# A change to a kernel

A Trainium2 kernel in raw Bass. Each change is traced through the code before it is run; then its result is given, and at the end why.

## The inputs

From the reference program:

~~~python
D_MODEL = 1024
BATCH = 1
SEQ = 256
DEPTH = 2
N_MIXERS = 3
D_PLE = 256
NORM_EPS = 1e-6
Q_BLOCK = 128
NEG_INF = -1e30
MLA_HEADS = 16
MLA_Q_RANK = 384
MLA_KV_RANK = 256
MLA_NOPE = 64
MLA_ROPE = 32
MLA_V = 64
ROPE_THETA = 10000.0
DIL_PATTERNS = ((128, 1), (512, 4), (2048, 16))
DIL_GROUPS = len(DIL_PATTERNS)
DIL_HEADS = 16
DIL_HEAD_DIM = 64
REL_BUCKETS = 32
REL_MAX_DIST = 2048
FOX_HEADS = 16
FOX_HEAD_DIM = 64
D_FF = -(-8 * D_MODEL // (3 * 256)) * 256
HEAD_DIM = 64
N_MIX_HEADS = D_MODEL // HEAD_DIM
CONV_WIDTH = D_MODEL // 4
CONV_GROUPS = CONV_WIDTH // HEAD_DIM
RET_HEADS = (N_MIX_HEADS - CONV_GROUPS) // 2
MOBA_HEADS = N_MIX_HEADS - CONV_GROUPS - RET_HEADS
RET_WIDTH = RET_HEADS * HEAD_DIM
MOBA_WIDTH = MOBA_HEADS * HEAD_DIM
IN_COLS = 4 * RET_WIDTH + 3 * MOBA_WIDTH + 3 * CONV_WIDTH
CONV_K = 3
RET_CHUNK = 128
MOBA_BLOCK = 256
MOBA_TOPK = 3
MOBA_Q_CHUNK = 16
REL_MAX_DIST_2 = 128
ROPE_BASE = 10000.0
DN_ALPHA = (2.0 * DEPTH) ** 0.25
def setup_inputs(seed=0):
    out = dict(first_inputs(seed))
    for name, value in second_inputs(seed + 1).items():
        if name != "x":
            out[name + "_2"] = value
    return out
def setup_inputs(seed=0):
    import zlib
    import numpy as np
    out = dict(_drawn_inputs(seed))
    spreads = {}
    factors = {'rel_bias_2': 4.709}
    for name, (base, spread) in spreads.items():
        noise = np.random.default_rng([zlib.crc32(name.encode()), seed]).standard_normal(out[name].shape)
        drawn = base * np.exp(spread * noise) if base else spread * noise
        out[name] = jnp.asarray(drawn.astype(out[name].dtype))
    for name, factor in factors.items():
        out[name] = (out[name] * factor).astype(out[name].dtype)
    return out
~~~

## The kernel

This version passes the check below. Parts that the changes do not touch are left out, as marked.

~~~python
from contextlib import ExitStack, contextmanager
import math
import numpy as np
import concourse.bass as bass
from concourse import mybir
F32 = mybir.dt.float32
F32R = mybir.dt.float32r
I32 = mybir.dt.int32
BF16 = mybir.dt.bfloat16
ALU = mybir.AluOpType
ACT = mybir.ActivationFunctionType
AX = mybir.AxisListType
P = 128
SEQ = 256
TB = SEQ // P
D = 1024
KT = D // P
D_FF = 2816
FT = D_FF // P
BANK = 512
# ... lines 21 to 29 left out
MLA_GROUP = 4
MLA_STEPS = 16 // MLA_GROUP
DIL = ((128, 1), (512, 4), (2048, 16))
NG = len(DIL)
PAIRS = 8
HD = 64
RH = 6
RW = RH * HD
BUCKETS = 32
CAUSAL_W = P + 2 * P
SPAN = 3 * P
# ... lines 41 to 45 left out
PROJ_N, FFN_OUT_N = KT // 2, FT // 2
TAIL1 = PROJ_N + FT + FFN_OUT_N + PROJ_N + 1
TAIL2 = PROJ_N + FT + FFN_OUT_N
MIX2_WIDTHS = (W,) * 9 + (3 * 384, 3 * 384, 2 * 384) + (W,) * 3
STAGES = (
# ... lines 51 to 53 left out
    ("w_dil", PAIRS, DIL_WIDTHS),
# ... lines 55 to 64 left out
C_MLA = 3
C_TAIL0 = C_MLA + MLA_STEPS * 3
C_DIL = C_TAIL0 + TAIL1
C_TAIL1 = C_DIL + PAIRS * 6
C_L2 = C_TAIL1 + TAIL1
C_L3 = C_L2 + len(MIX2_WIDTHS) + TAIL2
FIRST = (C_TAIL0, C_TAIL1, C_L2 + len(MIX2_WIDTHS), C_L3 + len(MIX2_WIDTHS))
C_WO = FIRST
C_IN = tuple(c + PROJ_N for c in FIRST)
C_OUT = tuple(c + FT for c in C_IN)
C_GATE = tuple(c + FFN_OUT_N for c in C_OUT[:2])
C_PROJ = tuple(c + PROJ_N for c in C_GATE)
# ... lines 77 to 85 left out
           T_PLE1: (2, 3, 4, 5), T_MIX3: (2, 3, 6, 7), T_MIX2: (0, 1, 2, 3),
           T_FFN2: (4, 5, 2, 3), T_FFN3: (4, 5, 2, 3),
           T_RET2: (6, 7), T_RET3: (6, 7)}
Y_AT = {("wo", 0): (3, 5), ("wo", 1): (0, 3), ("out", 0): (0, 6), ("out", 1): (0, 6), ("out", 2): (0, 4), ("out", 3): (0, 4)}
PAIRS_AT = ((4, 5), (6, 7), (2, 3))
ROWS_AT = {T_FFN0: ((3, 4, 7), (5, 6, 0)), T_DIL: ((4, 5), (6, 7)), T_FFN1: ((0, 1, 5), (4, 3, 0)),
           T_FFN2: ((0, 1, 6, 7), (4, 5, 0, 1)), T_FFN3: ((0, 1, 6, 7), (4, 5, 0, 1))}
# ... lines 93 to 98 stand in the diff
BIAS_AT = ((5, 0), (6, 0), (7, 0), (7, 32))
GAINED = (T_MLA, T_MLA_C, T_FFN0, T_DIL, T_FFN1)
YS = (("wo", 0), ("out", 0), ("proj", 0), ("wo", 1), ("out", 1), ("proj", 1), ("wo", 2), ("out", 2), ("wo", 3), ("out", 3))
def turn_at(t):
    return TURN_AT.get(t, (4, 5, 6, 7))
def turn_parts(t, tb):
    for k in range(TURN_HALVES[t]):
        b = tb * TURN_HALVES[t] + k
        yield b, turn_at(t)[b], range(4 * k, min(4 * k + 4, TURN_TILES[t]))
def y_at(name, l):
    return Y_AT.get((name, l), (0, 2))
def y_chunk(name, l):
    return {"wo": lambda: C_WO[l] + PROJ_N, "out": lambda: C_OUT[l] + FFN_OUT_N, "proj": lambda: C_PROJ[l] + 1}[name]() - 1
# ... lines 112 to 115 left out
def build(nc, x, pT, positions, inv_freq, gain_fm, gain_rows, onehot, rel_table, rel_table_2, causal, decay,
          ret_cos, ret_sin, ffn_conv, mix_conv, identity, weights, out):
    heads_all = NG * 16 + RH
# ... lines 119 to 121 left out
    with ctx:
        def sb(name, shape, dt=F32, at=ctx):
            return at.enter_context(nc.sbuf_tensor(name, shape, dt))
# ... lines 125 to 138 left out
        ident = sb("ident", [P, P])
# ... lines 140 to 143 left out
        rcos = sb("rcos", [P, TB, HD // 2])
        rsin = sb("rsin", [P, TB, HD // 2])
# ... lines 146 to 158 left out
        nmax = sb("nmax", [P, 2 * RH])
        rsum = sb("rsum", [P, 2 * RH])
        rinv = sb("rinv", [P, 2 * RH])
        rsum_q = sb("rsum_q", [P, 2, MLA_GROUP])
        rinv_q = sb("rinv_q", [P, 2, MLA_GROUP])
# ... lines 164 to 170 left out
        with ExitStack() as part:
            oneh = sb("oneh", [BUCKETS + 1, NG + 1, SPAN], F32, part)
            brow = sb("brow", [32 + RH, NG + 1, SPAN], F32, part)
# ... lines 174 to 180 left out
            qT = sb("qT", [MLA_HD, MLA_GROUP, SEQ], F32, part)
            kT = sb("kT", [MLA_HD, MLA_GROUP, SEQ], F32, part)
            prob0 = sb("prob0", [P, MLA_GROUP * CAUSAL_W], F32, part)
            probT0 = sb("probT0", [P, MLA_GROUP * 3, P], F32, part)
            over0 = sb("over0", [P, BANK], F32, part)
            table = sb("table", [BUCKETS + 1, heads_all], F32, part)
        with ExitStack() as part:
# ... lines 188 to 194 stand in the diff
        with ExitStack() as part:
            ret = sb("ret", [P, TB, 4 * RW], F32, part)
            rqk = sb("rqk", [P, RH, SEQ], F32, part)
            sc2 = sb("sc2", [P, RH, CAUSAL_W], F32, part)
            dec = sb("dec", [P, RH, CAUSAL_W], F32, part)
            mqk = sb("mqk", [P, RH // 2, 2, SEQ], F32, part)
            mvr = sb("mvr", [P, TB, RH, HD], F32, part)
# ... lines 202 to 208 left out
        psum = ctx.enter_context(nc.psum_tensor("psum", [P, 8, BANK], F32))
        flat = psum[:, :, :].rearrange("p b n -> p (b n)")
# ... lines 211 to 213 left out
        def y_rows(y, tb):
            return flat[:, y_at(*y)[tb] * BANK:y_at(*y)[tb] * BANK + D]
# ... lines 216 to 239 left out
        dbias_in = [sem("dbias0_in"), sem("dbias1_in")]
# ... lines 241 to 284 left out
        dqk_copied = sem("dqk_copied")
        d_copied = sem("d_copied")
        d_scored = sem("d_scored")
        d_maxed = sem("d_maxed")
        d_exped = sem("d_exped")
        d_inverted = sem("d_inverted")
        d_scaled = sem("d_scaled")
        d_turned = sem("d_turned")
        d_pt = sem("d_pt")
# ... lines 294 to 320 left out
        dve_step = sem("dve_step")
# ... lines 322 to 324 left out
        def _(sp):
            def load_x(tb):
                sp.dma_start(h[:, tb, :], x[tb * P:(tb + 1) * P, :]).then_inc(x_in[tb], 16)
            def stream(name, i, u, c):
# ... lines 329 to 332 left out
                src = weights[name][i, :, off:off + width]
                sp.dma_start(raw[:, c % SLOTS, 0:width], src).then_inc(landed[c % SLOTS], 16)
# ... lines 335 to 338 left out
            sp.dma_start(ident[:, :], identity).then_inc(ident_in, 16)
# ... lines 340 to 345 left out
            for dst, src in ((inv_f[:, :], inv_freq), (pos_i[:, :], positions), (mask[:, :], causal),
                             (fconv[:, :, :, :], ffn_conv), (mconv[:, :, :, :], mix_conv),
                             (rcos[:, :, :], ret_cos), (rsin[:, :, :], ret_sin)):
                sp.dma_start(dst, src).then_inc(const_in, 16)
# ... lines 350 to 352 left out
            sp.dma_start(table[0:BUCKETS, 0:NG * 16], rel_table).then_inc(bias_src_in, 16)
            sp.dma_start(table[0:BUCKETS, NG * 16:], rel_table_2).then_inc(bias_src_in, 16)
# ... lines 355 to 379 left out
        def _(pe):
            def mm(dst, lhsT, rhs, start, stop):
                return nc.tensor.matmul(dst, lhsT, rhs, start=start, stop=stop)
# ... lines 383 to 409 left out
            def begin(t, cs, cols, part):
                last = len(cs) - 1
# ... lines 412 to 470 left out
            def wide_chunk(c, m, n, lhs, at, down=False, second=lambda: None):
                hi, lo = chunk(c + m, D)
                for tb in range(TB):
                    if tb == 1:
                        second()
                    ins = wide_block(tb, m, hi, lo, n, lhs, at, down)
                ins.then_inc(chunk_used, 1)
            def wide_block(tb, m, hi, lo, n, lhs, at, down=False, midway=None):
                tok = slice(tb * P, (tb + 1) * P)
                dst = [psum[:, at[tb] + nb, :] for nb in range(2)]
                col = [slice(nb * BANK, (nb + 1) * BANK) for nb in range(2)]
# ... lines 482 to 513 left out
            def turn_tiles(t, tb, src, wait=False):
# ... lines 515 to 526 left out
            def ffn(l):
# ... lines 528 to 541 left out
                for m in range(FFN_OUT_N - HOLD):
                    pe.wait_ge(hidden_ready, l * FT + 2 * m + 2)
                    wide_chunk(C_OUT[l], m, FFN_OUT_N, (ht_hi, ht_lo), y_at("out", l),
                               second=(lambda: pe.wait_ge(hidden_ready, l * FT + FT - 2)) if m == 0 else lambda: None)
                pe.wait_ge(hidden_ready, l * FT + FT)
                wide_end(C_OUT[l], FFN_OUT_N, (ht_hi, ht_lo), y_at("out", l), (T_PLE0, T_PLE1, T_MIX3, None)[l], l >= 2)
            ot = (ot_hi, ot_lo)
            def wo(l, m):
                wide_chunk(C_WO[l], m, PROJ_N, ot, y_at("wo", l), l >= 2)
# ... lines 551 to 553 left out
            def ple(l, t, then):
# ... lines 555 to 561 left out
                wide_block(0, 3, *gate3, PROJ_N, xt, gate_at).then_inc(gate0_ready, 1)
                pe.wait_ge(p_ready, l + 1)
                proj = chunk(C_PROJ[l], D)
                wide_block(0, 0, *proj, 1, ot, proj_at).then_inc(y0_ready, 1)
                wide_block(1, 3, *gate3, PROJ_N, xt, gate_at).then_inc(chunk_used, 1)
                turn_block(then, 0)
                wide_block(1, 0, *proj, 1, ot, proj_at).then_inc(chunk_used, 1)
            def piece(k):
                return lambda kt: pe.wait_ge(piece_lo, 1 + max(p for p, (c, _, _, first) in enumerate(PIECES) if c == k and first <= kt))
# ... lines 571 to 590 left out
            def bias(g):
                n, (bank, at) = 16 if g < NG else RH, BIAS_AT[g]
                mm(psum[at:at + n, bank, 0:SPAN], table[:, 16 * g:16 * g + n], oneh[:, g, :], True, True).then_inc(bias_made, 1)
# ... lines 594 to 611 left out
            def mla_turn(step):
                pe.wait_ge(roped, step + 1)
                for n, qk in enumerate((q_rows, k_rows)):
                    if n == 1:
                        pe.wait_ge(heads_copied, step + 1)
                    for hh in range(MLA_GROUP):
                        for tb in range(TB):
                            bank, off = 3 + 2 * n + hh // 2, (hh % 2) * SEQ + tb * P
                            ins = nc.tensor.transpose(psum[0:MLA_HD, bank, off:off + P], qk[:, tb, hh, :], ident[:, :])
                ins.then_inc(qk_turned, 1)
            def mla_scores(step, first=False):
# ... lines 623 to 626 left out
                for hh in range(MLA_GROUP):
                    mm(psum[:, 0, hh * P:(hh + 1) * P], qT[:, hh, 0:P], kT[:, hh, 0:P], True, True)
                    ins = mm(flat[:, BANK + hh * SEQ:BANK + (hh + 1) * SEQ], qT[:, hh, P:SEQ], kT[:, hh, :], True, True)
                ins.then_inc(scored, 1)
            def spread(bank, off, qb, head0):
                for hh in range(2):
                    rows = slice(64 * hh, 64 * hh + 64)
                    inverse = rinv_q[:, qb, head0 + hh:head0 + hh + 1]
                    ins = mm(psum[rows, bank, off:off + P], inverse.to_broadcast([P, HD]), ident[:, :], True, True)
                return ins
            def mla_probs(step):
                pe.wait_ge(exped, 2 * step + 2)
                for j in range(3 * MLA_GROUP):
                    ins = nc.tensor.transpose(flat[:, j * P:(j + 1) * P], prob0[:, j * P:(j + 1) * P], ident[:, :])
                ins.then_inc(p_turned, 1)
            def mla_sum(step, bank_free):
                pe.wait_ge(pt_ready, step + 1)
                pe.wait_ge(sums_inverted, step + 1)
                for j in range(MLA_GROUP // 2):
                    for qb in range(2):
                        ins = spread(0, j * SEQ + qb * P, qb, 2 * j)
# ... lines 648 to 650 left out
                for hh in range(MLA_GROUP):
                    rows = slice(64 * (hh % 2), 64 * (hh % 2) + 64)
                    off = (hh // 2) * SEQ
                    far = MLA_GROUP + 2 * hh
                    mm(psum[rows, 7, off:off + P], v_rows[:, step % 2, 0, hh, :], probT0[:, hh, :], True, True)
                    mm(psum[rows, 7, off + P:off + SEQ], v_rows[:, step % 2, 0, hh, :], probT0[:, far, :], True, False)
                    ins = mm(psum[rows, 7, off + P:off + SEQ], v_rows[:, step % 2, 1, hh, :], probT0[:, far + 1, :], False, True)
# ... lines 658 to 660 left out
            bias(2)
            bias(3)
# ... lines 663 to 666 left out
            mla_sum(0, lambda: pe.wait_ge(brow_out, NG + 1))
# ... lines 668 to 673 left out
            last = MLA_STEPS - 1
            mla_scores(last)
            pe.wait_ge(ot_ready, 1)
            wo(0, 0)
# ... lines 678 to 680 left out
            mla_probs(last)
# ... lines 682 to 684 left out
            mla_sum(last, lambda: None)
            wo1(1).then_inc(chunk_used, 1)
            pe.wait_ge(ot_ready, last + 1)
            wo3 = wo_part(0, 3)
            wo3(0).then_inc(y0_ready, 1)
            wo2(1).then_inc(chunk_used, 1)
            wo3(1, lambda: turn_block(T_FFN0, 0)).then_inc(chunk_used, 1)
# ... lines 692 to 697 stand in the diff
                    pe.wait_ge(dqk_copied, NG * pair)
# ... lines 699 to 724 stand in the diff
                pe.wait_ge(d_copied, pair + 1)
                if pair > 0:
                    pe.wait_ge(d_ready, pair)
                pe.wait_ge(d_inverted, 2 * pair + 2)
                for qb in range(2):
                    spread(2, SEQ + qb * P, qb, 0)
                for g in range(NG):
                    for hh in range(2):
                        rows = slice(64 * hh, 64 * hh + 64)
                        mm(psum[rows, 2, 0:P], dv[:, par, 0, g, hh, :], probT1[:, hh, g, :], g == 0, g == NG - 1)
                for g in range(NG):
                    for kb in range(2):
                        for hh in range(2):
                            rows = slice(64 * hh, 64 * hh + 64)
                            ins = mm(psum[rows, 2, P:SEQ], dv[:, par, kb, g, hh, :], probT1[:, hh, NG + 2 * g + kb, :],
                                     g == 0 and kb == 0, g == NG - 1 and kb == 1)
# ... lines 741 to 757 stand in the diff
                d_values(n, 0)
# ... lines 759 to 779 stand in the diff
            wo2(1).then_inc(chunk_used, 1)
            wo3(1, lambda: turn_block(T_FFN1, 0)).then_inc(chunk_used, 1)
            ffn(1)
            ple(1, T_PLE1, T_MIX2)
            for l in (2, 3):
                n = l - 2
# ... lines 786 to 812 left out
                for f in range(RH):
                    for tb in range(TB):
                        off = 2 * BANK + f * SEQ + tb * P
                        ins = nc.tensor.transpose(flat[:, off:off + P], ret[:, tb, f * P:(f + 1) * P], ident[:, :])
# ... lines 817 to 821 left out
                for hh in range(RH):
                    rows = slice(64 * (hh % 2), 64 * (hh % 2) + 64)
                    q, k = mqk[rows, hh // 2, 0, :], mqk[rows, hh // 2, 1, :]
                    mm(logits[:, hh, near], q[:, 0:P], k[:, 0:P], True, True)
                    ins = mm(logits[:, hh, far], q[:, P:SEQ], k, True, True)
# ... lines 827 to 830 left out
                for hh in range(RH):
                    rows = slice(64 * (hh % 2), 64 * (hh % 2) + 64)
                    q, k = rqk[rows, hh // 2, :], rqk[rows, 3 + hh // 2, :]
                    mm(logits[:, hh, near], k[:, P:SEQ], q[:, P:SEQ], True, True)
                    ins = mm(logits[:, hh, far], k[:, 0:P], q, True, True)
# ... lines 836 to 838 left out
                for hh in range(RH):
                    o = slice(hh * HD, (hh + 1) * HD)
                    v = [ret[:, tb, 2 * RW + hh * HD:2 * RW + (hh + 1) * HD] for tb in range(TB)]
                    mm(psum[:, 2, o], dec[:, hh, far][:, 0:P], v[0], True, True)
                    mm(psum[:, 3, o], dec[:, hh, far][:, P:SEQ], v[0], True, False)
                    ins = mm(psum[:, 3, o], dec[:, hh, near], v[1], False, True)
                ins.then_inc(ret_summed, 1)
                pe.wait_ge(m_probs, n + 1)
                for j in range(3 * RH):
# ... lines 848 to 850 left out
                    ins = nc.tensor.transpose(flat[:, off:off + P], sc2[:, j // 3, (j % 3) * P:(j % 3 + 1) * P], ident[:, :])
# ... lines 852 to 855 left out
                for hh in range(RH):
                    rows = slice(64 * (hh % 2), 64 * (hh % 2) + 64)
# ... lines 858 to 867 left out
                wide_block(1, 0, *wo0, PROJ_N, ot, y_at("wo", l), True).then_inc(chunk_used, 1)
# ... lines 869 to 878 left out
        def _(act):
# ... lines 880 to 884 left out
            begun = [C_MLA]
            def ahead(c, lead=2):
# ... lines 887 to 889 left out
            def turn_hi_block(t, dst, tb):
                tok = slice(tb * P, (tb + 1) * P)
                for b, at, kts in turn_parts(t, tb):
                    act.wait_ge(turned, BANKS_BEFORE[t] + b + 1)
                    for n, kt in enumerate(kts):
                        src = psum[:, at, n * P:(n + 1) * P]
# ... lines 896 to 906 left out
            def y_squares(y, tb):
# ... lines 908 to 911 left out
                rows = y_rows(y, tb)
                for half in range(2):
                    squares(tb, rows[:, half * BANK:(half + 1) * BANK], 2 * tb + half, at=half * BANK).then_inc(squared, 1)
# ... lines 915 to 940 left out
            def ffn(l):
# ... lines 942 to 962 left out
                last = C_OUT[l] + FFN_OUT_N - 1
# ... lines 964 to 1056 left out
            def mla_exp(step):
                for qb in range(2):
                    act.wait_ge(maxed, 2 * step + qb + 1)
                    for hh in range(MLA_GROUP):
                        part = (slice(hh * P, (hh + 1) * P) if qb == 0
                                else slice(MLA_GROUP * P + hh * SEQ, MLA_GROUP * P + (hh + 1) * SEQ))
                        m = qb * MLA_GROUP + hh
                        ins = nc.scalar.activation(prob0[:, part], prob0[:, part], ACT.Exp, bias=nmax[:, m:m + 1],
                                                   accum_out=rsum_q[:, qb, hh:hh + 1])
                    ins.then_inc(exped, 1)
            def mla_pT(step):
                act.wait_ge(p_turned, step + 1)
                nc.scalar.activation(probT0[:, :, :].rearrange("p j q -> p (j q)"), flat[:, 0:3 * BANK],
# ... lines 1070 to 1078 left out
            ahead(C_MLA + 2)
            act.wait_ge(brow_out, NG + 1)
            for g in range(NG + 1):
                n = 16 if g < NG else RH
# ... lines 1083 to 1087 left out
            ahead(C_MLA + 5)
            mla_out(0)
            act.wait_ge(rows_stored, 16 * (NG + 1))
            toeplitz = bass.AP(tensor=bias_rows.tensor, offset=P - 1, ap=[[SPAN, heads_all], [-1, P], [1, 2 * P]])
            act.dma_start(bias_tiles, toeplitz).then_inc(tiles_stored, 16)
            for step in range(1, MLA_STEPS - 1):
# ... lines 1094 to 1096 left out
                ahead(C_MLA + 3 * step + 5)
                mla_out(step)
            last = MLA_STEPS - 1
            ahead(C_WO[0])
            mla_exp(last)
            ahead(C_WO[0] + 1)
            mla_pT(last)
            ahead(C_WO[0] + 1, LEAD)
            mla_out(last)
            ahead(C_WO[0] + 2, LEAD)
            border(T_FFN0, ("wo", 0), C_WO[0] + 3, True)
# ... lines 1108 to 1111 left out
            def load_dbias(pair, slot):
                of_head = bias_tiles[0:NG * 16, :, :].rearrange("(g r) q k -> r q g k", g=NG)
                for hh in range(2):
                    src = of_head[pair * 2 + hh]
                    act.dma_start(dbias[:, slot, hh, 0:3 * P].rearrange("p (g k) -> p g k", g=NG),
                                  src[:, :, P:]).then_inc(dbias_in[slot], 16)
                    act.dma_start(dbias[:, slot, hh, 3 * P:].rearrange("p (g k) -> p g k", g=NG),
                                  src).then_inc(dbias_in[slot], 16)
            def d_chunk(u, pair):
                ahead(C_DIL + 6 * pair + u)
            def d_copy(pair):
                par = pair % 2
                act.wait_ge(chunk_used, C_DIL + 6 * pair + 6)
                for tb in range(TB):
                    ins = nc.scalar.activation(dv[:, par, tb].rearrange("p g h d -> p (g h d)"), psum[:, 3 + tb, 0:3 * P],
                                               ACT.Copy, scale=rstd[:, tb:tb + 1])
                ins.then_inc(d_copied, 1)
# ... lines 1129 to 1135 stand in the diff
                nc.scalar.activation(probT1[:, hh].rearrange("p j q -> p (j q)"),
                                     flat[:, 5 * BANK:5 * BANK + 9 * P], ACT.Copy).then_inc(d_pt, 1)
            def d_out(pair):
                act.wait_ge(d_scaled, pair + 1)
                nc.scalar.activation(ot_hi[:, pair, :], psum[:, 2, 0:SEQ], ACT.Copy).then_inc(d_hi, 1)
            def d_step(pair):
# ... lines 1142 to 1156 stand in the diff
            load_dbias(0, 0)
            for u in range(6):
                d_chunk(u, 0)
            act.wait_ge(r_ready, 3)
            d_copy(0)
# ... lines 1162 to 1172 stand in the diff
            ahead(C_WO[1] + 2, LEAD)
            border(T_FFN1, ("wo", 1), C_WO[1] + 3, True)
            load_gain(4, 0)
            ffn(1)
            ple(1, T_MIX2)
            load_gain(5, 1)
            for l in (2, 3):
# ... lines 1180 to 1182 left out
                m_src = bias_tiles[NG * 16:, :, :].rearrange("h q k -> q h k")
# ... lines 1184 to 1186 left out
                for b in range(3):
                    ahead(c + 2 * b, LEAD - 1)
                    ahead(c + 2 * b + 1, LEAD - 1)
                    act.wait_ge(chunk_used, c + 2 * b + 2)
                    split = 3 * RW - 2 * BANK
                    for tb in range(TB):
                        src = psum[:, b % 2 + 2 * tb, :]
                        if b < 2:
                            ins = nc.scalar.activation(ret[:, tb, b * BANK:(b + 1) * BANK], src, ACT.Copy)
                        else:
                            nc.scalar.activation(ret[:, tb, 2 * BANK:3 * RW], src[:, 0:split], ACT.Copy)
                            ins = nc.scalar.activation(ret[:, tb, 3 * RW:], src[:, split:], ACT.Silu)
                    ins.then_inc(ret_copied, 1)
                for b in range(3):
                    ahead(c + 6 + b, LEAD - 1)
# ... lines 1202 to 1204 left out
                ahead(c + 9, LEAD - 1)
                act.wait_ge(ret_turned, n + 1)
                nc.scalar.activation(rqk[:, :, :].rearrange("p f t -> p (f t)"), flat[:, 2 * BANK:2 * BANK + RH * SEQ],
                                     ACT.Copy).then_inc(rqk_ready, 1)
                ahead(c + 10, LEAD - 1)
                ahead(c + 11, LEAD - 1)
# ... lines 1211 to 1214 left out
                ahead(c + 12, LEAD - 1)
                act.wait_ge(m_maxed, n + 1)
                for m in range(2 * RH):
                    part = sc2[:, m % RH, near if m < RH else far]
                    ins = nc.scalar.activation(part, part, ACT.Exp, bias=nmax[:, m:m + 1], accum_out=rsum[:, m:m + 1])
                ins.then_inc(m_exped, 1)
                ahead(c + 13, LEAD - 1)
# ... lines 1222 to 1225 left out
                nc.scalar.activation(probT2[:, 0:16, :].rearrange("p j q -> p (j q)"), flat[:, 4 * BANK:],
# ... lines 1227 to 1229 left out
                ahead(c + 14, LEAD)
# ... lines 1231 to 1233 left out
                nc.scalar.activation(ot_hi[:, 3:6, :].rearrange("p j t -> p (j t)"), flat[:, 4 * BANK:4 * BANK + 3 * SEQ],
                                     ACT.Copy).then_inc(m_hi, 1)
                ahead(C_WO[l], LEAD)
                for tb in range(TB):
                    turn_hi_block((T_RET2, T_RET3)[n], ot_hi, tb)
                for m in range(1, PROJ_N - 1):
                    ahead(C_WO[l] + m, LEAD)
                border(T_FFN[l], None, C_WO[l] + PROJ_N - 1, False)
                ffn(l)
        @block.vector
        def _(dve):
            v = nc.vector
            steps = [0, None, 0]
            def step(ins):
                steps[0] += 1
                ins.then_inc(dve_step, 1)
                dve.wait_ge(dve_step, steps[0] if steps[1] is None else steps[0] + steps[1] * steps[2])
# ... lines 1251 to 1303 left out
            def add_rms_y(y, slot, load, t):
                dve.wait_ge(g_in[slot], 16 * load)
                for tb in range(TB):
                    y_ready(y, tb)
                    rows = y_rows(y, tb)
# ... lines 1309 to 1320 left out
                    for half in range(2):
                        cols = slice(half * BANK, (half + 1) * BANK)
                        v.scalar_tensor_tensor(h[:, tb, cols], rows[:, cols], rstd[:, 2 + tb:3 + tb], h[:, tb, cols],
                                               ALU.mult, ALU.add).then_inc(rows_ready, 1)
# ... lines 1325 to 1348 left out
            def ffn(l):
                t = T_FFN[l]
                held = BEGUN[t]
                def tile(u, i):
# ... lines 1353 to 1366 left out
                    else:
# ... lines 1368 to 1372 left out
                        v.scalar_tensor_tensor(s[:, 2:], g[:, 0:SEQ - 2], cw[0], s[:, 2:], ALU.mult,
                                               ALU.add).then_inc(conv_ready, 1)
# ... lines 1375 to 1391 left out
            def ple(l, then):
                for tb in range(TB):
                    dve.wait_ge(sig_ready, TB * l + tb + 1)
                    y_ready(("proj", l), tb)
                    rows = flat[:, (4 + 2 * tb) * BANK:(6 + 2 * tb) * BANK]
                    for half in range(2):
                        cols = slice(half * BANK, (half + 1) * BANK)
                        step(v.tensor_tensor(rows[:, cols], rows[:, cols], t1[:, tb, cols], ALU.mult))
                        v.tensor_tensor(h[:, tb, cols], rows[:, cols], h[:, tb, cols], ALU.add).then_inc(rows_ready, 1)
                    turn_lo_block(then, xt_hi, xt_lo, tb)
            def layer_norm(y, load, t=None):
                for tb in range(TB):
                    y_ready(y, tb)
                    rows = y_rows(y, tb)
# ... lines 1406 to 1417 left out
                    for half in range(2):
                        cols = slice(half * BANK, (half + 1) * BANK)
                        v.scalar_tensor_tensor(h[:, tb, cols], rows[:, cols], rstd[:, tb:tb + 1], gbuf[:, 1, cols],
                                               ALU.mult, ALU.add).then_inc(rows_ready, 1)
# ... lines 1422 to 1454 left out
            v.tensor_scalar(ang[:, 1], size, -1.0, math.pi / 2, ALU.mult, ALU.add).then_inc(ang_ready, 1)
# ... lines 1456 to 1459 left out
            step(v.tensor_scalar(a, stat[:, 0:2 * TB], RMS_EPS, None, ALU.add))
            step(rsqrt_begin([(a, y, half, w)]))
            for n in range(3):
                step(v.tensor_tensor(w, y, y, ALU.mult))
                step(v.tensor_tensor(w, w, half, ALU.mult))
                ins = v.scalar_tensor_tensor(y, w, 1.5, y, ALU.add, ALU.mult)
# ... lines 1466 to 1481 left out
            def mla_kT(at):
                dve.wait_ge(qk_turned, at + 1)
                v.tensor_copy(kT[:, :, :].rearrange("p h t -> p (h t)"), flat[0:MLA_HD, 5 * BANK:7 * BANK]).then_inc(k_ready, 1)
            def mla_softmax(at):
                dve.wait_ge(scored, at + 1)
                parts = ((near4, psum[:, 0, :], mask[:, 0:P], P), (far4, flat[:, BANK:3 * BANK], mask[:, P:], SEQ))
                of = lambda tile, qb: tile[:, qb * MLA_GROUP:(qb + 1) * MLA_GROUP]
                for qb, (part, src, msk, k) in enumerate(parts):
                    step(v.scalar_tensor_tensor(by_head(prob0[:, part], k), by_head(src, k), MLA_HD ** -0.5,
                                                msk.unsqueeze(1).to_broadcast([P, MLA_GROUP, k]), ALU.mult, ALU.add))
                    v.tensor_reduce(of(nmax, qb), by_head(prob0[:, part], k), AX.X, ALU.max, negate=True).then_inc(maxed, 1)
                dve.wait_ge(exped, 2 * at + 2)
                v.reciprocal(rinv_q[:, :, :], rsum_q[:, :, :]).then_inc(sums_inverted, 1)
# ... lines 1495 to 1516 left out
            add_rms_y(("wo", 0), 0, 1, T_FFN0)
# ... lines 1518 to 1522 left out
            rms_r()
            r_rows(rb_dil, 2, T_DIL)
            def d_qk(u, par, pair, begun=False):
                if begun:
                    dve.wait_ge(rows_turned, BEGUN_BEFORE[T_DIL] + u + 1)
                else:
# ... lines 1529 to 1563 stand in the diff
            ffn(1)
            add_rms_y(("out", 1), 1, 2, T_PLE1)
            ple(1, T_MIX2)
            for l in (2, 3):
                n = l - 2
                c = C_MIX[l]
                for part in range(2):
                    dve.wait_ge(ret_copied, 3 * n + 1 + part)
                    qk = ret[:, :, part * RW:(part + 1) * RW].rearrange("p b (h d) -> p b h d", d=HD)
                    shape = [P, TB, RH, HD // 2]
                    size = TB * RH * HD // 2
                    tmp = [t1[:, :, :].rearrange("p b f -> p (b f)")[:, k * size:(k + 1) * size]
                           .rearrange("p (b h d) -> p b h d", b=TB, h=RH) for k in range(4)]
                    ins = rotate(qk[:, :, :, 0:HD // 2], qk[:, :, :, HD // 2:],
# ... lines 1578 to 1583 left out
                step(v.scalar_tensor_tensor(sc2[:, :, :], logits, HD ** -0.5, mbias[:, :, :], ALU.mult, ALU.add))
                v.tensor_reduce(nmax[:, 0:RH], sc2[:, :, near], AX.X, ALU.max, negate=True)
                v.tensor_reduce(nmax[:, RH:], sc2[:, :, far], AX.X, ALU.max, negate=True).then_inc(m_maxed, 1)
# ... lines 1587 to 1590 left out
                step(v.reciprocal(rinv[:, :], rsum[:, :]))
# ... lines 1592 to 1599 left out
                for k, op in ((2, None), (1, 1), (0, 2)):
                    for f in range(2):
                        if op is None:
                            ins = v.tensor_scalar(acc[:, f, :], prod[:, f, :], mconv[:, n, f, k:k + 1], None, ALU.mult)
                        else:
                            ins = v.scalar_tensor_tensor(acc[:, f, op:], prod[:, f, 0:SEQ - op], mconv[:, n, f, k:k + 1],
                                                         acc[:, f, op:], ALU.mult, ALU.add)
# ... lines 1607 to 1612 left out
                per_head = lambda a: a.rearrange("p b (h d) -> p b h d", d=HD)
                pairs = lambda s: s.rearrange("p (b h) -> p b h", b=TB)
                wide = lambda s: pairs(s).unsqueeze(3).to_broadcast([P, TB, RH, HD])
                step(v.tensor_reduce(pairs(mean12[:, :]), per_head(o_rows), AX.X, ALU.add))
                v.scalar_tensor_tensor(per_head(o_rows), wide(mean12[:, :]), -1.0 / HD, per_head(o_rows),
                                       ALU.mult, ALU.add).then_inc(ret_centered, 1)
                dve.wait_ge(ret_squared, n + 1)
                spread, w, root = [ret_stats[:, k, :] for k in range(3)]
                step(v.tensor_reduce(pairs(spread), per_head(sq), AX.X, ALU.add))
                step(v.tensor_scalar(spread, spread, 1.0 / HD, LN_EPS, ALU.mult, ALU.add))
                v.tensor_scalar(nhalf[:, :], spread, -0.5, None, ALU.mult)
                step(v.tensor_scalar(w.bitcast(I32), spread.bitcast(I32), 1, None, ALU.logical_shift_right))
                for y in (root, rstd[:, :]):
                    ins = v.tensor_scalar(y.bitcast(I32), w.bitcast(I32), -1, 0x5F3759DF, ALU.mult, ALU.add)
                step(ins)
                for _ in range(3):
                    step(v.tensor_tensor(w, root, rstd[:, :], ALU.mult))
                    step(v.tensor_tensor(w, w, nhalf[:, :], ALU.mult))
                    for y in (root, rstd[:, :]):
                        ins = v.scalar_tensor_tensor(y, w, 1.5, rstd[:, :], ALU.add, ALU.mult)
# ... lines 1633 to 1651 left out
def bucket_rows():
    d = (2 * P - 1 - np.arange(SPAN)).astype(np.int64)
    rows = np.zeros((BUCKETS + 1, NG + 1, SPAN), np.float32)
# ... lines 1655 to 1666 left out
        rows[bucket[valid], g, np.nonzero(valid)[0]] = 1.0
        rows[BUCKETS, g, ~valid] = NEG
    return rows
def constants():
# ... lines 1671 to 1679 left out
    rows = lambda t: np.ascontiguousarray(t.astype(np.float32).reshape(TB, P, HD // 2).transpose(1, 0, 2))
# ... lines 1681 to 1695 left out
def paired(w, n, left, right, step=P):
# ... lines 1697 to 1719 left out
        at = lambda g, kind: (3 * g + kind) * D + i * P
# ... lines 1721 to 1766 left out
~~~

## The check

Each version is built for the chip and then run in the instruction-level simulator with its race detector on. The run must end, and the outputs must be finite and agree with the reference within bounds. A version can fail by a data race, a semaphore race, a deadlock, NaN or inf, wrong values, a read of memory that it has not written, or a refusal by the build. The simulator fills memory that was never written with NaN and refuses most reads of bytes that still belong to an earlier tile.

## Change 1, to the kernel above

~~~diff
--- before.py
+++ after.py
@@ -93,6 +93,7 @@
 TURNED_AT = {T_FFN0: (1, 2, 3), T_DIL: (0, 1), T_FFN1: (2, 3, 0), T_FFN2: (2, 3, 0, 1), T_FFN3: (2, 3, 0, 1)}
 BEGUN = {t: len(at[0]) for t, at in ROWS_AT.items()}
 BEGUN_BEFORE = {t: sum(BEGUN[u] for u in ROWS_AT if u < t) for t in ROWS_AT}
+D_NEAR, D_FAR = (1, 5), (3, 6)
 PAIRED = tuple(FT - BEGUN[t] for t in T_FFN)
 FIRST_OF = {T_FFN0: C_IN[0], T_DIL: C_DIL, T_FFN1: C_IN[1], T_FFN2: C_IN[2], T_FFN3: C_IN[3]}
 R_AT = {T_FFN0: 7, T_DIL: 5, T_FFN1: 1}
@@ -188,7 +189,7 @@
             dqk = sb("dqk", [P, 2, NG, 2, SEQ], F32, part)
             dv = sb("dv", [P, 2, TB, NG, 2, HD], F32, part)
             dbias = sb("dbias", [P, 2, 2, 3 * NG * P], F32, part)
-            prob1 = sb("prob1", [P, 3 * NG * P], F32, part)
+            prob1 = sb("prob1", [P, 2, 3 * NG * P], F32, part)
             probT1 = sb("probT1", [P, 2, 3 * NG, P], F32, part)
             rb_dil = sb("rb_dil", [P, SEQ], F32, part)
             over1 = sb("over1", [P, SEQ], F32, part)
@@ -692,6 +693,8 @@
             ffn(0)
             ple(0, T_PLE0, T_DIL)
             def d_tiles(u, pair):
+                if u == 1 and pair > 0:
+                    pe.wait_ge(d_maxed, 4 * pair - 3)
                 if u == 2:
                     pe.wait_ge(dqk_copied, NG * pair + 1)
                 else:
@@ -699,26 +702,37 @@
                 tiles_product(C_DIL + 6 * pair + u, u % 2)
             def d_values(n, pair):
                 if n == 0 and pair > 0:
-                    pe.wait_ge(d_copied, pair)
+                    pe.wait_ge(d_maxed, 4 * pair - 2)
                 kts = (range(0, 3), range(3, 6), range(6, 8))[n]
                 rows_product(C_DIL + 6 * pair + 3 + n, 3 * P, kts, xt, [psum[:, 3, 0:3 * P], psum[:, 4, 0:3 * P]],
                              n == 0, n == 2)
-            def d_scores(pair, par, hh):
-                if hh == 0:
-                    pe.wait_ge(dqk_copied, NG * (pair + 1))
-                else:
-                    pe.wait_ge(d_pt, 2 * pair + 1)
-                rows = slice(64 * hh, 64 * hh + 64)
+            def d_near(hh, g):
+                return psum[:, D_NEAR[hh], g * P:(g + 1) * P]
+            def d_far(hh, g):
+                at = D_FAR[hh] * BANK + g * SEQ
+                return flat[:, at:at + SEQ]
+            def d_scores(pair, par):
+                pe.wait_ge(dqk_copied, NG * (pair + 1))
+                pe.wait_ge(d_copied, pair + 1)
+                if pair > 0:
+                    pe.wait_ge(d_pt, 2 * pair)
+                qk = [dqk[64 * hh:64 * hh + 64, par] for hh in range(2)]
                 for g in range(NG):
-                    q, k = dqk[rows, par, g, 0, :], dqk[rows, par, g, 1, :]
-                    mm(psum[:, 5, g * P:(g + 1) * P], q[:, 0:P], k[:, 0:P], True, True)
-                    ins = mm(flat[:, 6 * BANK + g * SEQ:6 * BANK + (g + 1) * SEQ], q[:, P:SEQ], k[:, :], True, True)
+                    for hh in range(2):
+                        mm(d_far(hh, g), qk[hh][:, g, 0, P:SEQ], qk[hh][:, g, 1, :], True, True)
+                for g in range(NG):
+                    for hh in range(2):
+                        ins = mm(d_near(hh, g), qk[hh][:, g, 0, 0:P], qk[hh][:, g, 1, 0:P], True, True)
                 ins.then_inc(d_scored, 1)
             def d_turn(pair, hh):
                 pe.wait_ge(d_exped, 4 * pair + 2 * hh + 2)
+                if hh == 0:
+                    pe.wait_ge(d_maxed, 4 * pair + 4)
+                else:
+                    pe.wait_ge(d_pt, 2 * pair + 1)
                 for j in range(3 * NG):
                     ins = nc.tensor.transpose(flat[:, 5 * BANK + j * P:5 * BANK + (j + 1) * P],
-                                              prob1[:, j * P:(j + 1) * P], ident[:, :])
+                                              prob1[:, hh, j * P:(j + 1) * P], ident[:, :])
                 ins.then_inc(d_turned, 1)
             def d_values_sum(pair, par):
                 pe.wait_ge(d_pt, 2 * pair + 2)
@@ -741,17 +755,15 @@
                 ins.then_inc(d_summed, 1)
             def d_step(pair):
                 par, nxt = pair % 2, pair + 1
-                d_scores(pair, par, 0)
+                d_scores(pair, par)
                 d_tiles(0, nxt)
+                d_tiles(1, nxt)
                 d_turn(pair, 0)
-                d_tiles(1, nxt)
-                d_scores(pair, par, 1)
                 d_tiles(2, nxt)
                 d_turn(pair, 1)
-                d_values(0, nxt)
+                for n in range(3):
+                    d_values(n, nxt)
                 d_values_sum(pair, par)
-                d_values(1, nxt)
-                d_values(2, nxt)
             begin_tiles(T_DIL, C_DIL, lambda: turn_r(3, T_DIL))
             d_tiles(2, 0)
             for n in range(3):
@@ -759,21 +771,20 @@
             for pair in range(PAIRS - 1):
                 d_step(pair)
             last = PAIRS - 1
-            d_scores(last, 1, 0)
+            d_scores(last, 1)
             pe.wait_ge(d_ready, 2)
-            pe.wait_ge(d_copied, PAIRS)
-            wo(1, 0)
+            pe.wait_ge(d_maxed, 4 * last + 1)
+            wide_chunk(C_WO[1], 0, PROJ_N, ot, y_at("wo", 1), second=lambda: pe.wait_ge(d_maxed, 4 * last + 2))
             d_turn(last, 0)
             pe.wait_ge(d_ready, 4)
             wo1 = wo_part(1, 1)
             wo1(0)
-            d_scores(last, 1, 1)
+            d_turn(last, 1)
             pe.wait_ge(d_ready, 6)
             wo2 = wo_part(1, 2)
             wo2(0)
-            d_turn(last, 1)
+            d_values_sum(last, 1)
             wo1(1).then_inc(chunk_used, 1)
-            d_values_sum(last, 1)
             pe.wait_ge(d_ready, PAIRS)
             wo3 = wo_part(1, 3)
             wo3(0).then_inc(y0_ready, 1)
@@ -1129,7 +1140,8 @@
             def d_exp(pair, hh):
                 for qb, part in enumerate((slice(0, 3 * P), slice(3 * P, 9 * P))):
                     act.wait_ge(d_maxed, 4 * pair + 2 * hh + qb + 1)
-                    nc.scalar.activation(prob1[:, part], prob1[:, part], ACT.Exp, bias=nmax[:, qb:qb + 1],
+                    col = 2 * hh + qb
+                    nc.scalar.activation(prob1[:, hh, part], prob1[:, hh, part], ACT.Exp, bias=nmax[:, col:col + 1],
                                          accum_out=rsum_q[:, qb, hh:hh + 1]).then_inc(d_exped, 1)
             def d_pcopy(pair, hh):
                 act.wait_ge(d_turned, 2 * pair + hh + 1)
@@ -1142,15 +1154,16 @@
                 nxt = pair + 1
                 load_dbias(nxt, nxt % 2)
                 d_chunk(0, nxt)
+                if pair > 0:
+                    d_out(pair - 1)
                 d_exp(pair, 0)
                 d_chunk(1, nxt)
+                d_exp(pair, 1)
+                d_chunk(2, nxt)
                 d_pcopy(pair, 0)
-                d_chunk(2, nxt)
-                d_exp(pair, 1)
                 d_chunk(3, nxt)
                 d_pcopy(pair, 1)
                 d_chunk(4, nxt)
-                d_out(pair)
                 d_chunk(5, nxt)
                 d_copy(nxt)
             act.wait_ge(tiles_stored, 16)
@@ -1162,11 +1175,12 @@
             for pair in range(PAIRS - 1):
                 d_step(pair)
             last = PAIRS - 1
+            d_out(last - 1)
             d_exp(last, 0)
             ahead(C_WO[1])
+            d_exp(last, 1)
             d_pcopy(last, 0)
             ahead(C_WO[1] + 1)
-            d_exp(last, 1)
             d_pcopy(last, 1)
             ahead(C_WO[1] + 1, LEAD)
             d_out(last)
@@ -1529,35 +1543,49 @@
                     dve.wait_ge(chunk_used, C_DIL + 6 * pair + u + 1)
                 v.tensor_tensor(dqk[:, par, u], psum[:, u % 2, :].rearrange("p (a t) -> p a t", a=2),
                                 rb_dil[:, :].unsqueeze(1).to_broadcast([P, 2, SEQ]), ALU.mult).then_inc(dqk_copied, 1)
-            def d_step(pair, par, loads, ahead=True):
-                dve.wait_ge(dbias_in[par], 16 * 4 * loads)
-                for hh in range(2):
-                    bias = dbias[:, par, hh, :]
-                    dve.wait_ge(d_scored, 2 * pair + hh + 1)
-                    parts = ((slice(0, 3 * P), psum[:, 5, 0:3 * P]),
-                             (slice(3 * P, 9 * P), flat[:, 6 * BANK:6 * BANK + 6 * P]))
-                    for qb, (part, src) in enumerate(parts):
-                        step(v.scalar_tensor_tensor(prob1[:, part], src, HD ** -0.5, bias[:, part], ALU.mult, ALU.add))
-                        v.tensor_reduce(nmax[:, qb:qb + 1], prob1[:, part], AX.X, ALU.max, negate=True).then_inc(d_maxed, 1)
-                    dve.wait_ge(d_exped, 4 * pair + 2 * hh + 2)
-                    v.reciprocal(rinv_q[:, :, hh:hh + 1], rsum_q[:, :, hh:hh + 1]).then_inc(d_inverted, 1)
-                    if ahead:
-                        for u in ((0, 1), (2,))[hh]:
-                            d_qk(u, 1 - par, pair + 1)
+            def d_scale(pair):
                 dve.wait_ge(d_summed, pair + 1)
                 step(v.tensor_copy(over1[:, :], psum[:, 2, SEQ:2 * SEQ]))
                 v.tensor_tensor(psum[:, 2, 0:SEQ], psum[:, 2, 0:SEQ], over1[:, :], ALU.mult).then_inc(d_scaled, 1)
+            def d_lo(pair):
                 dve.wait_ge(d_hi, pair + 1)
                 sl = bass.ds(pair, 1)
                 v.tensor_tensor(ot_lo[:, sl, :].rearrange("p j t -> p (j t)"), psum[:, 2, 0:SEQ],
                                 ot_hi[:, sl, :].rearrange("p j t -> p (j t)").bitcast(F32), ALU.subtract).then_inc(d_ready, 1)
+            def d_step(pair, par, loads, begun=True, ahead=True):
+                dve.wait_ge(dbias_in[par], 16 * 4 * loads)
+                if begun and ahead:
+                    d_scale(pair - 1)
+                dve.wait_ge(d_scored, pair + 1)
+                for hh in range(2):
+                    bias = dbias[:, par, hh, :]
+                    near_at, far_at = D_NEAR[hh] * BANK, D_FAR[hh] * BANK
+                    parts = ((slice(0, 3 * P), flat[:, near_at:near_at + 3 * P]),
+                             (slice(3 * P, 9 * P), flat[:, far_at:far_at + 6 * P]))
+                    for qb, (part, src) in enumerate(parts):
+                        col = 2 * hh + qb
+                        out = prob1[:, hh, part]
+                        step(v.scalar_tensor_tensor(out, src, HD ** -0.5, bias[:, part], ALU.mult, ALU.add))
+                        v.tensor_reduce(nmax[:, col:col + 1], out, AX.X, ALU.max, negate=True).then_inc(d_maxed, 1)
+                    if hh == 0 and begun:
+                        if not ahead:
+                            d_scale(pair - 1)
+                        d_lo(pair - 1)
+                for hh in range(2):
+                    dve.wait_ge(d_exped, 4 * pair + 2 * hh + 2)
+                    v.reciprocal(rinv_q[:, :, hh:hh + 1], rsum_q[:, :, hh:hh + 1]).then_inc(d_inverted, 1)
+                if ahead:
+                    for u in range(NG):
+                        d_qk(u, 1 - par, pair + 1)
             for u in range(NG):
                 d_qk(u, 0, 0, u < BEGUN[T_DIL])
-            d_step(0, 0, 1)
+            d_step(0, 0, 1, False)
             with loop(PAIRS // 2 - 1, 2 * (2 * 2 + 1)) as i:
                 for u in range(2):
                     d_step(1 + u + 2 * i, 1 - u, 1 + u + i)
-            d_step(PAIRS - 1, 1, PAIRS // 2, False)
+            d_step(PAIRS - 1, 1, PAIRS // 2, ahead=False)
+            d_scale(PAIRS - 1)
+            d_lo(PAIRS - 1)
             add_rms_y(("wo", 1), 0, 2, T_FFN1)
             rms_r()
             r_rows(rb_ffn, 3, T_FFN1)
~~~

### Trace

1. The hunks in order.
 - Constants `D_NEAR=(1,5)`, `D_FAR=(3,6)`: PSUM banks for scores.
 - `prob1` gains a head axis, +4608 B per partition.
 - `d_tiles`: u=1 also waits `d_maxed`. `d_values`: waits `d_maxed` where it waited `d_copied`. `d_scores`: both heads in one call, banks 1,3,4 and 5,6,7, one `d_scored` per pair. `d_turn`: new `d_maxed`/`d_pt` waits.
 - PE `d_step` and the PE tail: reordered, with `wo(1,0)` expanded.
 - ACT `d_exp`: `nmax` columns 2hh+qb. ACT `d_step` and tail: reordered, `d_out` one pair late.
 - DVE: `d_scale`, `d_lo` split off and delayed a pair; first and tail calls changed.

2. Space. The seven tensors of the second part are all printed: 12288+6144+18432+9216+9216+1024+1024 = 57344 B. Parts opened as separate `ExitStack`s are alternatives. The printed part of the third is 46080 B with seven lines left out, so the exact peak cannot be formed; growth is small. Shifted addresses hold `probT1`, `rb_dil` and `over1`, first written in the dilated layer, after MLA and FFN work.

3. Shapes. `d_far(0,g)` starts at 1536+256g: g=0,1 in bank 3, g=2 in bank 4 columns 0-255; none straddles. Head 1 lies likewise in banks 6,7. DVE reads `far_at:far_at+768` and `near_at:near_at+384`, the same columns. `nmax` has 12 columns and 4 are used.

4. Row tiles. Are heads 0 and 1 (partitions 0-63 and 64-127, different row tiles) put into one bank together? The PSUM page of the Trainium skill says two row tiles must not write one bank at once. Head 0 goes only to 1,3,4 and head 1 only to 5,6,7, so the interleaving is bank-disjoint.

5. Bank 1. Scores write it after `dqk_copied >= NG*(pair+1)`, so `d_qk(1,pair)` has read it. `d_tiles(1,nxt)` overwrites it after `d_maxed >= 4*nxt-3 = 4p+1`, counted by the reduce that follows the stepped read of near head 0. Pair 0 waits for 1, pair 3 for 13, pair 6 for 25. Ordered.

6. Banks 3,4. `d_scores` waits `d_copied >= pair+1`, so ACT has read this pair's values. `d_values(0,nxt)` waits `4*nxt-2 = 4p+2`, after far head 0 was read. The dropped `d_copied` wait is covered by the one earlier on PE.

7. Banks 5-7. `d_scores` waits `d_pt >= 2*pair`, both earlier copies. `d_turn(·,0)` waits `4*pair+4`, so head 1's scores are read; `d_turn(·,1)` waits `d_pt >= 2*pair+1`, so head 0's turn is copied. For pair 0, the earlier users of these banks feed `r_rows` and `d_qk` on DVE, before the third `dqk_copied`.

8. Bank 2, now held longer. `d_values_sum(p)` for p>0 waits `d_ready >= p`, given by `d_lo(p-1)` inside DVE step p. `d_out(p-1)` waits `d_scaled >= p`; `d_lo` waits `d_hi`. PE, DVE, ACT, DVE take turns.

9. SBUF reuse.
 - `prob1[:,hh]`: DVE rewrites it at p+1 after `d_scored >= p+2`, which PE posts after both turns of p; matmuls complete in order.
 - `nmax`: rewritten after `d_exped >= 4p+4`.
 - `rsum_q`: ACT rewrites it after a `d_maxed` that DVE posts after both reciprocals of p.
 - `rinv_q`: rewritten after `d_scale(p)` waited `d_summed`, in the last step too, since that `d_scale` precedes the reciprocals.
 - `probT1`: `d_pcopy(p+1,0)` waits `d_turned >= 2p+3`, posted after `d_values_sum(p)`.
 - `dbias`: `load_dbias(nxt)` reuses pair p-1's slot; ACT passed `d_exp(p-1,1)`, which waited `d_maxed >= 4p`. Closed.

10. Does an early `d_scale` form a cycle? Step p of DVE starts with `d_summed >= p`. PE posts it after `d_values_sum(p-1)`, needing `d_pt`, `d_inverted` and `d_copied` of p-1 and `d_ready >= p-1`; all come from DVE step p-1 or ACT step p-1. No term of step p is needed.

11. A middle trip, p=3. PE: scores, tiles 0, tiles 1 (`d_maxed` 13), turn 0 (`d_exped` 14, `d_maxed` 16), tiles 2 (`dqk_copied` 13), turn 1 (`d_exped` 16, `d_pt` 7), values, sum. DVE: `d_scale(2)`, maxes 13,14, `d_lo(2)` (needs `d_hi` 3), maxes 15,16, reciprocals, then `d_qk`. ACT: `d_out(2)` before the exps, so `d_hi` arrives. `dqk_copied` 13 follows `d_exped` 16, which needs neither turn nor tiles 2. No cycle.

12. `ahead`'s body is left out. Even if `d_chunk(u)` had to wait until chunk u itself is used: chunk 1 needs max 13; chunk 2 needs both exps, already issued before `d_chunk(2)`; chunk 3 needs turn 1, whose `d_pcopy(·,0)` precedes `d_chunk(3)`; chunks 4,5 need nothing later on ACT. In the other direction, PE uses tiles 1 before turn 0, and ACT reaches `d_chunk(1)` before `d_pcopy(·,0)`. No cycle.

13. Counts. A DVE loop trip covers two steps of 1 (`d_scale`) + 4 stepped adds = 10, equal to `2 * (2 * 2 + 1)`. Step 0 has 4 and is unrolled; the last has 5. Pairs 1..6 come from i=0..2 with slots 1,0 and loads 1+u+i, matching 64 per slot load. `d_scored` is one per pair, waited as `pair+1`.

14. The tail, last=7. ACT waits `d_scaled` 7 in `d_out(6)`. DVE with `ahead=False` first waits `d_scored` 8, takes maxes 29,30, then `d_scale(6)` and `d_lo(6)`. `d_scores(7)` needs nothing from `d_out(6)`, so no cycle. `wide_chunk` for C_WO[1] writes banks 0,1 after `d_maxed` 29 and banks 3,4, through `second`, after 30. `down` defaults to False, as `l >= 2` gave for l=1.

15. After that, `d_turn(7,1)` waits `d_pt` 15; ACT gets there after `ahead(C_WO[1])`, `d_exp(7,1)` and `d_pcopy(7,0)`. `ahead(C_WO[1]+1)` now comes after `d_exp(7,1)` and precedes `d_pcopy(7,1)`. In the passing order `wo1(1)` came after a turn needing the exp that followed this same `ahead`, so that `ahead` cannot wait for chunk 1's use. `d_values_sum(7)` needs `d_ready` 7, given by `d_lo(6)`; `d_ready` 8 comes from the closing `d_scale(7)`, `d_lo(7)`, fed by `d_out(7)`.

16. Values. Bias, scale, max column, sum slot `rsum_q[:, qb, hh]` and `probT1[:, hh]` agree per head, and the near part reads q rows 0-127, the far part q rows 128-255. The arithmetic is unchanged.

17. No fault was found. The riskiest new access is `d_tiles(1,nxt)` over the near scores in bank 1, closed by `pe.wait_ge(d_maxed, 4 * pair - 3)`. What remains is the left-out helpers and the unformed peak of space. The forecast is a pass.

Verdict before the run: it passes the check (chance of passing: 87 in 100).

### Result

The version passed the check.

## Why change 1 passed

A near version failed with a data race:

~~~text
PsumBankConflict: PSUM bank conflict (core 0): DVE READ(psum) and the earlier PE WRITE(psum) both use PSUM bank 1, partitions 0-31, and nothing orders them: the earlier instruction is PE instruction #3746 and engine DVE is only synchronized with PE instructions through #3734.
Prior Instruction I-5228 :  PE Matmult out=[dt.float32@psum_set+512:[[4096, 128], [1, 512]]] in=[dt.float32r@w_hi_set+7680:[[12288, 128], [1, 512]], dt.float32r@ot_lo_set+256:[[2048, 128], [1, 128]]] start_tensor_calc=False stop_tensor_calc=False tile_size=(128, 128) tile_position=(0, 0) 
[cut]
~~~

From that version to this one (the hunks that bear on the fault; 3 others are left out):

~~~diff
--- before.py
+++ after.py
@@ -94,4 +94,5 @@
 BEGUN = {t: len(at[0]) for t, at in ROWS_AT.items()}
 BEGUN_BEFORE = {t: sum(BEGUN[u] for u in ROWS_AT if u < t) for t in ROWS_AT}
+D_NEAR, D_FAR = (1, 5), (3, 6)
 PAIRED = tuple(FT - BEGUN[t] for t in T_FFN)
 FIRST_OF = {T_FFN0: C_IN[0], T_DIL: C_DIL, T_FFN1: C_IN[1], T_FFN2: C_IN[2], T_FFN3: C_IN[3]}
@@ -702,12 +703,12 @@
             def d_values(n, pair):
                 if n == 0 and pair > 0:
-                    pe.wait_ge(d_maxed, 4 * pair - 1)
+                    pe.wait_ge(d_maxed, 4 * pair - 2)
                 kts = (range(0, 3), range(3, 6), range(6, 8))[n]
                 rows_product(C_DIL + 6 * pair + 3 + n, 3 * P, kts, xt, [psum[:, 3, 0:3 * P], psum[:, 4, 0:3 * P]],
                              n == 0, n == 2)
             def d_near(hh, g):
-                return psum[:, (5, 1)[hh], g * P:(g + 1) * P]
+                return psum[:, D_NEAR[hh], g * P:(g + 1) * P]
             def d_far(hh, g):
-                at = (6, 3)[hh] * BANK + g * SEQ
+                at = D_FAR[hh] * BANK + g * SEQ
                 return flat[:, at:at + SEQ]
             def d_scores(pair, par):
@@ -771,5 +774,6 @@
             d_scores(last, 1)
             pe.wait_ge(d_ready, 2)
-            wide_chunk(C_WO[1], 0, PROJ_N, ot, y_at("wo", 1), second=lambda: pe.wait_ge(d_maxed, 4 * PAIRS))
+            pe.wait_ge(d_maxed, 4 * last + 1)
+            wide_chunk(C_WO[1], 0, PROJ_N, ot, y_at("wo", 1), second=lambda: pe.wait_ge(d_maxed, 4 * last + 2))
             d_turn(last, 0)
             pe.wait_ge(d_ready, 4)
@@ -1551,10 +1555,10 @@
             def d_step(pair, par, loads, begun=True, ahead=True):
                 dve.wait_ge(dbias_in[par], 16 * 4 * loads)
-                if begun:
+                if begun and ahead:
                     d_scale(pair - 1)
                 dve.wait_ge(d_scored, pair + 1)
                 for hh in range(2):
                     bias = dbias[:, par, hh, :]
-                    near_at, far_at = (5, 1)[hh] * BANK, (6, 3)[hh] * BANK
+                    near_at, far_at = D_NEAR[hh] * BANK, D_FAR[hh] * BANK
                     parts = ((slice(0, 3 * P), flat[:, near_at:near_at + 3 * P]),
                              (slice(3 * P, 9 * P), flat[:, far_at:far_at + 6 * P]))
~~~

The tightest place is the tail. `d_scores(last, 1)` puts head 0's near scores in bank `D_NEAR[0]`, bank 1, and the output projection then writes banks 0 and 1 for its first token half, since `y_at("wo", 1)` is (0, 3). The line that keeps it right is `pe.wait_ge(d_maxed, 4 * last + 1)`, count 29. DVE posts that count with the reduce that follows the stepped `scalar_tensor_tensor` reading bank 1. `second` then waits for 30 before banks 3 and 4.

The near version had head 1's near scores in bank 1 (`(5, 1)[hh]`) and called `wide_chunk` with no `d_maxed` wait before its first half; `4 * PAIRS` guarded only the second. Its message names a PE write at `psum_set+512`, bank 1, from `w_hi` and `ot_lo_set+256`, which is tile 1, tokens 0 to 127: this first half. The DVE reader is not named; it is likely the read of head 1's near scores.

The rule comes from the message, and the Trainium skill's PSUM page agrees: two engines on one bank and quadrant must be ordered. Swapping the heads' banks also lets the projection start after the first maximum, not the third.

On a chip. No chip run of this version is shown, and a pass in the simulator leaves that open.

The trace in hindsight. The forecast was right. Step 14 decided it: "writes banks 0,1 after `d_maxed` 29 and banks 3,4, through `second`, after 30", the very order the near version lacked. Step 17 named instead the per-pair form of the same bank 1 hazard, `d_tiles(1,nxt)`, as riskiest; step 5 had closed it correctly.

One clause of step 10 is off, without harm: `d_copied` of pair p-1 is posted by `d_copy(nxt)` at the end of ACT step p-2 (for p=1, by the `d_copy(0)` before the steps), not by ACT step p-1. It comes earlier than the step says, so its conclusion stands.

Steps 12 and 15 reasoned around the left-out body of `ahead`, and step 7 around the left-out pair 0 start; step 2 could not form the peak of space. The result settles these for this build and simulator run: it fits, and no deadlock or race arose.

To carry over. When attention scores are moved into PSUM banks that the next projection also writes, check the peeled last iteration separately: its first write to each such bank must be ordered after the read of that bank's own scores, here by a wait on the count posted after that read.
